# A change to a kernel

A Trainium2 kernel in raw Bass. Each change is traced through the code before it is run; then its result is given, and at the end why.

## The inputs

From the reference program:

~~~python
D_MODEL = 1024
BATCH = 1
SEQ = 256
DEPTH = 2
HEAD_DIM = 64
GROUP_HEADS = 4
GROUP_WIDTH = GROUP_HEADS * HEAD_DIM
N_GROUPS = 4
MIX_WIDTH = N_GROUPS * GROUP_WIDTH
ROPE_THETA = 10000.0
EPS = 1e-6
Q_BLOCK = 128
NEG = -1e30
MLA_Q_RANK = 192
MLA_KV_RANK = 128
MLA_NOPE = 64
MLA_ROPE = 32
MLA_V = 64
MLA_QK = MLA_NOPE + MLA_ROPE
SWA_KV_HEADS = 2
WINDOW = 128
MOBA_BLOCK = 256
MOBA_TOPK = 3
D_FF = 2816
CONV_WIDTH = 3
PLE_DIM = 256
SB_COLS = 3 * GROUP_WIDTH
MLA_COLS = MLA_Q_RANK + MLA_KV_RANK + MLA_ROPE
SWA_COLS = GROUP_WIDTH + 2 * SWA_KV_HEADS * HEAD_DIM
MOBA_COLS = 3 * GROUP_WIDTH
OFF_SB = 0
OFF_MLA = OFF_SB + SB_COLS
OFF_SWA = OFF_MLA + MLA_COLS
OFF_MOBA = OFF_SWA + SWA_COLS
N_IN = OFF_MOBA + MOBA_COLS
kernel_name = 'hybrid_parallel_head_groups_block'
_drawn_inputs = setup_inputs
def setup_inputs(seed: int = 0) -> dict:
    key = jax.random.key(seed)
    ks = jax.random.split(key, 32)
    f32 = jnp.float32
    def nrm(k, shape, fan_in):
        return jax.random.normal(k, shape, f32) * (fan_in ** -0.5)
    def gain(k, shape):
        return 1.0 + 0.05 * jax.random.normal(k, shape, f32)
    L = DEPTH
    return {
        'x': jax.random.normal(ks[0], (BATCH, SEQ, D_MODEL), f32),
        'p': jax.random.normal(ks[1], (DEPTH, BATCH, SEQ, PLE_DIM), f32),
        'positions': jnp.tile(jnp.arange(SEQ, dtype=jnp.int32)[None, :], (BATCH, 1)),
        'attn_norm': gain(ks[2], (L, D_MODEL)),
        'w_in': nrm(ks[3], (L, D_MODEL, N_IN), D_MODEL),
        'mla_q_norm': gain(ks[4], (L, MLA_Q_RANK)),
        'mla_w_uq': nrm(ks[5], (L, MLA_Q_RANK, GROUP_HEADS * MLA_QK), MLA_Q_RANK),
        'mla_kv_norm': gain(ks[6], (L, MLA_KV_RANK)),
        'mla_w_ukv': nrm(ks[7], (L, MLA_KV_RANK, GROUP_HEADS * (MLA_NOPE + MLA_V)), MLA_KV_RANK),
        'mla_q_gain': gain(ks[8], (L, MLA_QK)),
        'mla_k_gain': gain(ks[9], (L, MLA_QK)),
        'swa_q_gain': gain(ks[10], (L, HEAD_DIM)),
        'swa_k_gain': gain(ks[11], (L, HEAD_DIM)),
        'swa_sinks': 0.5 * jax.random.normal(ks[12], (L, GROUP_HEADS), f32),
        'moba_q_gain': gain(ks[13], (L, HEAD_DIM)),
        'moba_k_gain': gain(ks[14], (L, HEAD_DIM)),
        'group_norm': gain(ks[15], (L, MIX_WIDTH)),
        'w_o': nrm(ks[16], (L, MIX_WIDTH, D_MODEL), MIX_WIDTH * 2 * DEPTH),
        'ffn_norm': gain(ks[17], (L, D_MODEL)),
        'w_up': nrm(ks[18], (L, D_MODEL, 2 * D_FF), D_MODEL),
        'conv_w': nrm(ks[19], (L, CONV_WIDTH, 2 * D_FF), CONV_WIDTH),
        'conv_b': 0.01 * jax.random.normal(ks[20], (L, 2 * D_FF), f32),
        'w_down': nrm(ks[21], (L, D_FF, D_MODEL), D_FF * 2 * DEPTH),
        'ple_proj': nrm(ks[22], (L, PLE_DIM, D_MODEL), PLE_DIM * 2 * DEPTH),
        'ple_gate': nrm(ks[23], (L, D_MODEL, D_MODEL), D_MODEL),
    }
def setup_inputs(seed=0):
    import zlib
    import numpy as np
    out = dict(_drawn_inputs(seed))
    spreads = {}
    factors = {'mla_q_norm': 4.667,
     'mla_q_gain': 4.278,
     'mla_k_gain': 4.526,
     'swa_q_gain': 4.066,
     'swa_k_gain': 4.485,
     'swa_sinks': 64.0,
     'moba_q_gain': 4.8,
     'moba_k_gain': 4.567,
     'conv_b': 8.0}
    for name, (base, spread) in spreads.items():
        noise = np.random.default_rng([zlib.crc32(name.encode()), seed]).standard_normal(out[name].shape)
        drawn = base * np.exp(spread * noise) if base else spread * noise
        out[name] = __import__('jax').numpy.asarray(drawn.astype(out[name].dtype))
    for name, factor in factors.items():
        out[name] = (out[name] * factor).astype(out[name].dtype)
    return out
~~~

## The kernel

This version passes the check below. Parts that the changes do not touch are left out, as marked.

~~~python
from contextlib import ExitStack
import numpy as np
import concourse.bass as bass
from concourse import mybir
F32 = mybir.dt.float32
F32R = mybir.dt.float32r
BF16 = mybir.dt.bfloat16
I32 = mybir.dt.int32
ALU = mybir.AluOpType
ACT = mybir.ActivationFunctionType
AX = mybir.AxisListType
P = 128
D = 1024
SEQ = 256
DEPTH = 2
TT = SEQ // P
KT = D // P
# ... lines 18 to 23 left out
QR, KVR = 192, 128
NOPE, PE_DIM = 64, 32
QK = NOPE + PE_DIM
DFF = 2816
FT = DFF // P
PLE = 256
# ... lines 30 to 55 left out
STEPS = FT // 2
# ... lines 57 to 87 left out
NB = _cols(8)
# ... lines 89 to 93 left out
GROUP_ORDER = [SB, MLA, MOBA, SWA]
PER_LAYER = {
# ... lines 96 to 109 stand in the diff
}
PAIRED = (0, 2, 1, 3)
GROUPED = (0, 1, 2, 3)
EVEN_ODD = ((slice(0, HD), slice(0, H, 2)), (slice(HD, P), slice(1, H, 2)))
# ... lines 114 to 117 left out
AT_START, AT_MIDDLE, AT_GATE = (4, 5, 6, 7), (4, 6, 5, 7), (4, 5, 6, 7)
PROJ_BANKS = (4, 6, 5, 7)
def part_heads(order, part):
    if part == 1:
# ... lines 122 to 129 stand in the diff
        def sem(name):
            return ctx.enter_context(nc.semaphore(name))
# ... lines 132 to 137 left out
        hT = sb("hT", [P, KT, SEQ])
# ... lines 139 to 142 left out
        pT = sb("pT", [P, 2, SEQ])
        ng = sb("ng", [P, 2 * D])
        gcol = sb("gcol", [P, DEPTH, KT])
        rrow = sb("rrow", [P, SEQ])
# ... lines 147 to 153 stand in the diff
        causal = sb("causal", [P, P], BF16)
# ... lines 155 to 168 left out
        pr = sb("pr", [P, 2, TT, 512])
# ... lines 170 to 181 left out
        with nc.sbuf_tensor("pt_r", [P, 1536], F32R) as pt_r:
# ... lines 183 to 189 stand in the diff
            "p (t h n) -> p t h n", t=TT, h=H)
# ... lines 191 to 203 left out
        raw_landed = [sem(f"raw_landed{n}") for n in range(DEEP)]
        h_made = sem("h_made")
        l_made = sem("l_made")
        ffn_l_made = sem("ffn_l_made")
        w_used = sem("w_used")
# ... lines 209 to 214 stand in the diff
        rope_step, rope_arg, rope_sin = sem("rope_step"), sem("rope_arg"), sem("rope_sin")
        rope_done = sem("rope_done")
# ... lines 217 to 230 stand in the diff
            t, half = divmod(i, 2)
            return t, slice(half * 512, (half + 1) * 512)
# ... lines 233 to 236 left out
        def unit_done(eng, layer, u, turn=0):
            eng.wait_ge(w_used, turn * 6 + (layer * UNITS + u + 1 + RING))
# ... lines 239 to 243 left out
        def ffn_lows(layer, u):
# ... lines 245 to 252 stand in the diff
                    slot, k = u % DEEP, src.shape[1]
                    if layer or u >= DEEP:
                        sp.wait_ge(w_used, turn * 6 + (layer * UNITS + u - DEEP + 1 + RING))
# ... lines 256 to 259 left out
                def load_up(s, half, u, turn=0):
                    w = w_up[layer].rearrange("(k p) n -> p k n", p=P)
                    load(w[:, :, bass.ds(s * 256 + half * DFF, 256)], u, turn)
                def load_down(s, u, turn=0):
# ... lines 264 to 272 stand in the diff
                for s in range(LOOP_FROM):
                    for half in range(2):
                        load_up(s, half, unit_gate(s) + half)
# ... lines 276 to 282 stand in the diff
                        for half in range(2):
# ... lines 284 to 289 left out
            for i in range(4):
                t, c = quarter(i)
                sp.wait_ge(F["x_done"], 4 * (DEPTH - 1) + i + 1)
                sp.dma_start(out[0, t * P:(t + 1) * P, c], x[:, t, c]).then_inc(out_landed, 16)
            sp.wait_ge(out_landed, 16 * 4)
        @block.gpsimd
        def _(pool):
# ... lines 297 to 322 left out
            for layer in range(DEPTH):
                base = before(layer)
                def low(u, turn=0):
                    slot, n = u % DEEP, COLS[u]
                    pool.wait_ge(h_made, turn * 6 + highs(layer, u))
                    pool.tensor_tensor(wl[:, slot, 0:n], raw[:, slot, 0:n],
                                       wh[:, u % RING, 0:n].bitcast(F32), ALU.subtract
                                       ).then_inc(ffn_l_made, 1)
                def x_root(n, t):
                    pool.wait_ge(F["x_squared"], base["x_squared"] + 4 * n + 2 * t + 2)
                    chained(pool.tensor_tensor(stat(ST_X + 4 + t), stat(ST_X + 2 * t),
                                               stat(ST_X + 2 * t + 1), ALU.add))
                    chained(mean(ST_X + 4 + t, 1, D))
                    pool.tensor_tensor(stat(ST_X + 6 + t), stat(ST_X + 4 + t), neg_half[:, 0:1],
                                       ALU.pow).then_inc(F["roots"], 1)
                def group_root(n):
                    pool.wait_ge(F["group_sq"], base["group_sq"] + TT * (n + 1))
                    chained(mean(ST_G + 4 * n, TT, GW))
                    inverse_root(ST_G + 4 * n, TT).then_inc(F["roots"], 1)
                def query_scale(rs, r, width):
                    pool.tensor_scalar(stat(rs, 8).rearrange("p (t h) -> p t h", t=TT), r,
                                       width ** -0.5, 0.0, ALU.mult, ALU.add
                                       ).then_inc(F["roots"], 1)
                def heads_root(a, kh, rs, n):
                    m = TT * (H + kh)
                    pool.wait_ge(F["sums_ready"], base["sums_ready"] + n)
                    chained(mean(a, m, HD))
# ... lines 350 to 364 stand in the diff
                            return sg[:, a:a + n].unsqueeze(1).broadcast_to([P, TT, n])
# ... lines 366 to 374 left out
                inverse_root(ST_L, 4).then_inc(F["roots"], 1)
# ... lines 376 to 404 left out
        def _(act):
            act.dma_start(pos_i[:], positions.rearrange("a (t p) -> p (a t)", p=P),
                          allow_slow_non_contiguous=True).then_inc(pos_landed, 16)
            act.dma_start(gcol[:], attn_cols).then_inc(gcol_landed, 16)
            def x_square(i):
# ... lines 410 to 418 stand in the diff
                    slot, n = u % DEEP, COLS[u]
                    act.wait_ge(raw_landed[slot],
                                (turn * (6 // DEEP) + (layer * (UNITS // DEEP) + u // DEEP + 1)) * 16)
                    last = u - RING
                    while last in WHOLE:
                        last -= RING
                    act.wait_ge(w_used, turn * 6 + (layer * UNITS + last + 1 + RING))
                    act.activation(wh[:, u % RING, 0:n], raw[:, slot, 0:n], ACT.Copy
                                   ).then_inc(h_made, 1)
                def x_high(n, banks, quarters=range(4)):
# ... lines 429 to 434 stand in the diff
                        else:
                            act.wait_ge(F["xT_ready"], base["xT_ready"] + n + k + 1)
                            src = ps[:, banks[k], :].rearrange("p (k n) -> p k n", k=4)
                        act.activation(hT_h[:, c[0], c[1]], src, ACT.Copy
                                       ).then_inc(F["xT_high"], 1)
                def copied(dst, src, ready, n, done, **kw):
                    if ready == "unit":
                        unit_done(act, layer, n)
                    else:
                        act.wait_ge(F[ready], base[ready] + n)
                    act.activation(dst, src, ACT.Copy, **kw).then_inc(F[done], 1)
# ... lines 446 to 452 left out
                def exps(g, rs, den, order=PAIRED, parts=range(PARTS)):
# ... lines 454 to 457 left out
                    for part in parts:
                        act.wait_ge(F["softmax_bias"], base["softmax_bias"] + PARTS * g + part + 1)
# ... lines 460 to 462 left out
                        for i, col in enumerate(cols):
                            c = PART_COLS[part].start + i * w
                            act.activation(pb[:, c:c + w],
                                           ps[:, PART_BANKS[part], i * w:(i + 1) * w], ACT.Exp,
                                           bias=stat(NB + col), scale=stat(rs + col),
# ... lines 468 to 483 left out
                if layer:
                    act.wait_ge(F["x_done"], 4 * layer)
                    x_square(3).then_inc(F["x_squared"], 1)
# ... lines 487 to 492 left out
                if layer == 0:
                    act.wait_ge(consts_made, 12)
# ... lines 495 to 502 stand in the diff
                           "pr_ready")
                for t in range(TT):
# ... lines 505 to 512 stand in the diff
                           ps[:, 4 + t, 0:384].rearrange("p (k n) -> p k n", k=3),
# ... lines 514 to 517 left out
                for t in range(TT):
                    copied(mq[:, t].rearrange("p h n -> p (h n)"), ps[:, 4 + 2 * t, 0:H * QK],
                           "mla_up", 1 + t, "mla_up_ready")
                    copied(pr[:, 0, t, :], ps[:, 5 + 2 * t, :], "lat_T", 2, "mla_up_ready")
                act.wait_ge(F["mla_up_ready"], base["mla_up_ready"] + 4)
# ... lines 523 to 529 stand in the diff
                        mkv[:, t, :, 0:NOPE], ACT.Square).then_inc(F["squared"], 1)
                for t in range(TT):
                    rooted(v_sb[:, t, :], ps[:, t, 0:256], t, "unit", M_SB_V, "v_ready")
# ... lines 533 to 550 left out
                act.wait_ge(F["pr_ready"], base["pr_ready"] + 4)
                act.wait_ge(F["sums_ready"], base["sums_ready"] + 2)
                act.activation(rot[:], pr[:, 1], ACT.Square).then_inc(F["squared"], 1)
# ... lines 554 to 631 left out
                def mlp(s, par, this, u, turn=0):
# ... lines 633 to 635 left out
                    if not (isinstance(s, int) and s < 2):
                        act.wait_ge(F["g_low"], base["g_low"] + s - 1)
                    for half in range(2):
                        unit_done(act, layer, this + half, turn)
                        for j in range(2):
                            f = bass.ds(s * 2 + (half * FT + j), 1)
                            act.activation(cv[par][:, 2 * half + j, :],
                                           ps[:, bank + half, j * 256:(j + 1) * 256],
                                           ACT.Identity, bias=conv[:, 3, f],
                                           scale=conv[:, 2, f]).then_inc(F["tap2"], 1)
# ... lines 646 to 649 left out
                    act.activation(cv[par][:, 0:2, :], cv[par][:, 0:2, :], ACT.Silu
                                   ).then_inc(F["silu"], 1)
                    act.wait_ge(F["prod"], base["prod"] + s + 1)
                    if not (isinstance(s, int) and s < 2):
                        unit_done(act, layer, this + 2, turn)
                    act.activation(gT_h[:, par], cv[par][:, 0:2, :], ACT.Copy
# ... lines 656 to 662 stand in the diff
                    for j in range(2):
# ... lines 664 to 669 left out
                for b in range(4):
# ... lines 671 to 677 left out
                    if layer + 1 < DEPTH and b:
                        act.wait_ge(F["x_done"], base["x_done"] + b)
                        x_square(b - 1).then_inc(F["x_squared"], 1)
        @block.tensor
        def _(pe):
            pe.sem_inc(w_used, RING)
            pe.wait_ge(consts_made, 12)
            for layer in range(DEPTH):
# ... lines 686 to 695 left out
                def split_product(dst, a_h, a_l, b_h, b_l, start, stop):
                    pe.matmul(dst, a_h, b_h, start=start, stop=False, skip_group_check=True)
# ... lines 698 to 707 stand in the diff
                        if u in WHOLE:
                            mm = pe.matmul(o, hT[:, k, tok], raw[:, slot, c], start=k == 0,
                                           stop=k == KT - 1, skip_group_check=True)
                        else:
                            mm = split_product(o, hT_h[:, k, tok], hT_l[:, k, tok],
                                               wh[:, high, c], wl[:, slot, c], k == 0,
                                               k == KT - 1)
                    if t == TT - 1 and i == n - 1:
                        mm.then_inc(w_used, 1)
                def project(u, banks, col):
                    for t in range(TT):
                        project_tile(u, t, banks, col)
                def project_T(u, bank):
                    slot, high = unit(u)
                    for j in range(2):
                        for k in range(KT):
                            c = slice(k * 256 + j * P, k * 256 + (j + 1) * P)
                            mm = split_product(ps[:, bank, j * 256:(j + 1) * 256],
                                               wh[:, high, c], wl[:, slot, c], hT_h[:, k, :],
                                               hT_l[:, k, :], k == 0, k == KT - 1)
                    mm.then_inc(w_used, 1)
                def x_T(src, banks, ready, free=None, quarters=range(4)):
                    for k in quarters:
                        t, half = divmod(k, 2)
                        if free and half == 0:
# ... lines 733 to 742 stand in the diff
                                              src[:, t, c:c + P], ident[:])
                        mm.then_inc(F["xT_ready"], 1)
# ... lines 745 to 790 left out
                def pv(g, v, bank, order=PAIRED):
                    for part in range(PARTS):
                        pe.wait_ge(F["pt_ready"], base["pt_ready"] + PARTS * g + part + 1)
# ... lines 794 to 799 left out
                        for i, h in enumerate(order[part:part + 2]):
                            for k in range(TT):
                                c = PART_COLS[part].start + i * 256 + k * P
                                mm = pe.matmul(ps[:, bank, 256 + h * HD:256 + (h + 1) * HD],
                                               pt[:, c:c + P], v(h, k), start=(k == 0),
# ... lines 805 to 854 stand in the diff
                    pe.matmul(o, cT[:, 0, tok], uq[:, 0, :], start=True, stop=False)
# ... lines 856 to 863 stand in the diff
                for b in range(2):
# ... lines 865 to 880 left out
                def mla_T(t):
# ... lines 882 to 885 left out
                    mm.then_inc(F["mla_T"], 1)
                pe.wait_ge(F["v_ready"], base["v_ready"] + 2)
                pe.wait_ge(F["mla_qk"], base["mla_qk"] + 2)
# ... lines 889 to 1013 left out
                def project_p(n):
                    slot, _ = unit(U_PROJ)
                    t, half = divmod(n, 2)
                    for k in range(2):
                        c = slice(k * D + half * 512, k * D + half * 512 + 512)
                        mm = pe.matmul(ps[:, PROJ_BANKS[n], :], pT[:, k, t * P:(t + 1) * P],
                                       raw[:, slot, c], start=k == 0, stop=k == 1)
                    if n < 3:
# ... lines 1022 to 1027 stand in the diff
                pe.wait_ge(F["mix_ready"], base["mix_ready"] + 4)
                project_out(4)
# ... lines 1030 to 1123 left out
        def _(dve):
            tt, stt, ts = dve.tensor_tensor, dve.scalar_tensor_tensor, dve.tensor_scalar
# ... lines 1126 to 1135 left out
            def rope_angles():
                dve.wait_ge(pos_landed, 16)
                rope_chained(dve.tensor_copy(pos_f[:], pos_i[:]))
                dve.wait_ge(consts_made, 7)
                angle, turns = tmp[:, 128:192], tmp[:, 192:256]
                for t in range(TT):
                    rope_chained(ts(angle[:, t * 32:(t + 1) * 32], inv_freq[:], pos_f[:, t:t + 1],
                                    None, ALU.mult))
                rope_chained(ts(turns, angle, float(1.0 / (2.0 * np.pi)), MAGIC, ALU.mult,
                                ALU.add))
                rope_chained(ts(turns, turns, -MAGIC, None, ALU.add))
                for part in TWO_PI:
                    rope_chained(stt(angle, turns, -part, angle, ALU.mult, ALU.add))
                pi = 3.1415925
                rope_chained(ts(tmp[:, 0:64], angle, pi, -pi, ALU.min, ALU.max))
                rope_chained(ts(tmp[:, 64:128], tmp[:, 0:64], -1.0, None, ALU.mult))
                rope_chained(tt(tmp[:, 64:128], tmp[:, 64:128], tmp[:, 0:64], ALU.min))
                ts(tmp[:, 64:128], tmp[:, 64:128], float(np.pi / 2), None, ALU.add
                   ).then_inc(rope_arg, 1)
            def rope_tables():
                dve.wait_ge(rope_sin, 2)
                dve.tensor_copy(rope_c[:, :, 32:64], rope_c[:, :, 0:32])
                chained(ts(rope_s[:, :, 0:32], rope_s[:, :, 32:64], -1.0, None, ALU.mult))
                for a in range(2):
                    dve.tensor_copy(rope_c32[:, :, a * 16:(a + 1) * 16], rope_c[:, :, 0:32:2])
                    last = dve.tensor_copy(rope_s32[:, :, a * 16:(a + 1) * 16],
                                           rope_s[:, :, a * 32:(a + 1) * 32:2])
                last.then_inc(rope_done, 1)
                dve.wait_ge(rope_done, 1)
            def turned(layer, k):
                base = before(layer)
                t, half = divmod(k, 2)
                dve.wait_ge(F["xT_ready"], base["xT_ready"] + k + 1)
                c = slice(4 * half, 4 * half + 4)
                tt(hT[:, c, t * P:(t + 1) * P],
                   ps[:, AT_START[k], :].rearrange("p (k n) -> p k n", k=4),
                   gcol[:, layer, c].unsqueeze(2).broadcast_to([P, 4, P]), ALU.mult
                   ).then_inc(F["hT_ready"], 1)
            for layer in range(DEPTH):
                base = before(layer)
                def norm(n):
                    for i in range(4):
                        t, c = quarter(i)
                        dve.wait_ge(F["roots"], base["roots"] + 10 * n + t + 1)
                        g = ng[:, G_FFN + c.start:G_FFN + c.stop]
                        stt(hn[:, t, c], x[:, t, c], stat(ST_X + 6 + t), g, ALU.mult, ALU.mult
                            ).then_inc(F["hn_ready"], 1)
                def x_low(n, banks, quarters=range(4)):
# ... lines 1184 to 1189 stand in the diff
                        tt(hT_l[o], src, hT_h[o].bitcast(F32), ALU.subtract
# ... lines 1191 to 1203 left out
                def rotated(kh, name):
                    if kh == H:
                        tt(rot[:], rot[:], tmp2, ALU.add).then_inc(F[name], 1)
# ... lines 1207 to 1215 left out
                def low(u):
                    slot, n = u % DEEP, COLS[u]
                    dve.wait_ge(h_made, highs(layer, u))
                    tt(wl[:, slot, 0:n], raw[:, slot, 0:n], wh[:, u % RING, 0:n].bitcast(F32),
                       ALU.subtract).then_inc(l_made, 1)
# ... lines 1221 to 1240 left out
                def row_max(g, rs, order=PAIRED, sinks=None):
                    if g:
                        dve.wait_ge(F["probs_ready"], base["probs_ready"] + 8 * g)
                    for part in range(PARTS):
                        heads = part_heads(order, part)
                        def col(a):
# ... lines 1247 to 1263 left out
                def probs_out(g):
                    group_low(g)
                    dve.wait_ge(F["pv_ready"], base["pv_ready"] + g + 1)
                    for part in range(PARTS):
                        dve.wait_ge(F["probs_T"], base["probs_T"] + PARTS * g + part + 1)
# ... lines 1269 to 1275 left out
                def divided(n, bank, den, pv_n):
                    dve.wait_ge(F["pv_ready"], base["pv_ready"] + pv_n)
                    chained(dve.reciprocal(stat(RDEN, 8), stat(den, 8)))
                    tt(out_heads(n), ps[:, bank, :].rearrange("p (t h n) -> p t h n", t=TT, h=H),
                       stat(RDEN, 8).rearrange("p (t h) -> p t h", t=TT).unsqueeze(3)
                       .broadcast_to([P, TT, H, HD]), ALU.mult).then_inc(F["group_out"], 1)
                def group_norm(n):
                    dve.wait_ge(F["roots"], base["roots"] + 7 + n)
                    c = GROUP_ORDER[n] * GW
                    for t in range(TT):
                        last = stt(hn[:, t, c:c + GW], hn[:, t, c:c + GW],
                                   stat(ST_G + 4 * n + 2 + t),
                                   ng[:, G_GROUP + c:G_GROUP + c + GW], ALU.mult, ALU.mult)
# ... lines 1289 to 1309 stand in the diff
                    last = dve.tensor_reduce(stat(a, 2), rot[:, :, c:c + w], AX.X, ALU.add)
# ... lines 1311 to 1326 left out
                chained(tt(kp, pr[:, 0, :, QR + KVR:MLA_COLS],
                           sg[:, S_MLAK + NOPE:S_MLAK + QK].unsqueeze(1)
# ... lines 1329 to 1335 stand in the diff
                        v = pr[:, 0, t, c:c + w]
# ... lines 1337 to 1356 stand in the diff
                unit_done(dve, layer, M_SB_K)
                sb_rooted(slice(0, P), slice(H, H + 2), 3, 1.0)
                low(5)
# ... lines 1360 to 1370 left out
                rope32(qpe, qpe, [tmp[:, 512 + 256 * a:768 + 256 * a].rearrange(
                    "p (t h n) -> p t h n", t=TT, h=H) for a in range(2)], [P, TT, H]
                    ).then_inc(F["mla_qk"], 1)
                dve.wait_ge(F["roots"], base["roots"] + 4)
# ... lines 1375 to 1439 left out
                def add_to_x(name, unit, done):
                    for b in range(4):
# ... lines 1442 to 1446 left out
                        tt(x[:, t, c], x[:, t, c], ps[:, b, :], ALU.add).then_inc(F[done], 1)
# ... lines 1448 to 1451 left out
                def mlp(s, par):
                    bank = 4 + 2 * par
                    for tap, name, before in ((1, "tap1", "tap2"), (0, "conv_done", "tap1")):
                        d = 2 - tap
                        for i in range(4):
# ... lines 1457 to 1460 left out
                            stt(o, ps[:, bank + half, j * 256:j * 256 + SEQ - d],
                                conv[:, tap, f], o, ALU.mult, ALU.add).then_inc(F[name], 1)
                    dve.wait_ge(F["silu"], base["silu"] + s + 1)
                    dve.wait_ge(F["conv_done"], base["conv_done"] + s * 4 + 4)
                    g = cv[par][:, 0:2, :]
                    tt(g, g, cv[par][:, 2:4, :], ALU.mult).then_inc(F["prod"], 1)
# ... lines 1467 to 1472 stand in the diff
                    for j in range(2):
# ... lines 1474 to 1476 left out
                for b in range(4):
# ... lines 1478 to 1482 left out
                    tt(x[:, t, c], x[:, t, c], hn[:, t, c], ALU.add).then_inc(F["x_done"], 1)
# ... lines 1484 to 1486 left out
def kernel(x, p, positions, attn_norm, w_in, mla_q_norm, mla_w_uq, mla_kv_norm, mla_w_ukv,
# ... lines 1488 to 1491 left out
    a = {k: np.asarray(v) for k, v in locals().items() if k not in ("bacc", "run_bass_kernel_spmd")}
    norm_gains = np.concatenate([a["attn_norm"], a["ffn_norm"], a["group_norm"]], axis=1)
    attn_cols = a["attn_norm"].reshape(DEPTH, KT, P).transpose(2, 0, 1)
# ... lines 1495 to 1506 stand in the diff
                   dynamic_dma_scratch_size=1024)
    args = [nc.dram_tensor(k, v.shape, mybir.dt.from_np(v.dtype), kind="ExternalInput").ap()
            for k, v in arrays.items()]
# ... lines 1510 to 1513 left out
~~~

## The check

Each version is built for the chip and then run in the instruction-level simulator with its race detector on. The run must end, and the outputs must be finite and agree with the reference within bounds. A version can fail by a data race, a semaphore race, a deadlock, NaN or inf, wrong values, a read of memory that it has not written, or a refusal by the build. The simulator fills memory that was never written with NaN and refuses most reads of bytes that still belong to an earlier tile.

## Change 1, to the kernel above

~~~diff
--- before.py
+++ after.py
@@ -96,14 +96,14 @@
     "x_squared": 8, "roots": 12, "hn_ready": 4, "xT_ready": 12, "hT_ready": 4, "diag_made": 1, "row_root": 1,
     "xT_high": 12, "xT_low": 12, "pr_ready": 8, "squared": 7, "sums_ready": 4, "ssk_ready": 1,
     "lat_done": 2, "lat_T": 2, "cT_ready": 2, "mla_up": 2, "mla_up_ready": 4, "v_ready": 6,
-    "mla_qk": 2, "mla_T": 2, "mT_ready": 4, "conv_T": 1, "conv_ready": 1, "moba_qk": 1,
+    "mla_qk": 2, "mla_T": 2, "mT_ready": 4, "rrow_ready": 1, "moba_qk": 1,
     "moba_T": 2, "mobaT_ready": 6, "swa_qk": 1, "swa_T": 2, "swaT_ready": 6, "sbT_ready": 3,
     "scores_ready": 9, "softmax_bias": 9, "sink_arg": 3,
     "sink_exp": 1, "probs_ready": 24, "probs_T": 9, "pt_ready": 9, "pv_ready": 4,
     "group_out": 4, "group_sq": 8, "group_done": 4, "sb_z": 3, "sb_abs": 3, "sb_exp": 3,
     "sb_log": 3, "sb_soft": 3, "sp_high": 3, "sp_low": 3, "sb_minus": 3, "sb_probs": 3, "groups_T": 4, "mix_ready": 4, "mix_low": 4,
     "wo_done": 3, "x_mid": 4, "tap2": 4 * STEPS, "tap1": 4 * STEPS, "conv_done": 4 * STEPS,
-    "silu": STEPS, "prod": STEPS, "g_high": STEPS, "g_low": STEPS, "p_T": 1, "pT_ready": 1,
+    "silu": STEPS, "prod": STEPS, "g_high": STEPS, "g_low": STEPS,
     "proj_done": 3, "pp_ready": 4, "down_done": 3, "x_mlp": 4, "gate_ready": 3, "sigmoid": 4, "ple_term": 4,
     "x_done": 4, "tables": 1, "sg_landed": 16, "uq_landed": 16, "uq2_landed": 16,
     "ukv_landed": 16, "conv_landed": 16, "p_landed": 16, "ng_landed": 16,
@@ -122,8 +122,8 @@
         return slice(0, H)
     heads = order[part:part + 2]
     return slice(H + heads[0], H + heads[1] + 1, heads[1] - heads[0])
-def build(nc, x_in, p_in, positions, w_in, w_uq, w_ukv, attn_cols, norm_gains, small_gains, w_o, w_up,
-          conv_rows, w_down, ple_proj, ple_gate, out):
+def build(nc, x_in, x_cols, p_cols, positions, w_in, w_uq, w_ukv, attn_cols, norm_gains,
+          small_gains, w_o, w_up, conv_cols, w_down, ple_proj, ple_gate, out):
     with ExitStack() as ctx:
         def sb(name, shape, dt=F32):
             return ctx.enter_context(nc.sbuf_tensor(name, shape, dt))
@@ -147,7 +147,6 @@
         sg = sb("sg", [P, S_ALL])
         uq = sb("uq", [P, 2, H * QK])
         ukv = sb("ukv", [P, H * 2 * HD])
-        p_sb = sb("p_sb", [P, TT, PLE])
         conv = sb("conv", [P, 4, 2 * FT])
         ident = sb("ident", [P, P])
         ident_b = sb("ident_b", [P, P], BF16)
@@ -183,7 +182,6 @@
             pass
         pt = sb("pt", [P, 1536])
         st = sb("st", [P, ST_ALL])
-        conv_raw = sb("conv_raw", [2 * FT, 4, P])
         neg_half = sb("neg_half", [P, 16])
         ps = ctx.enter_context(nc.psum_tensor("ps", [P, 8, 512], F32))
         mk = hT[:].rearrange("p k n -> p (k n)")[:, 0:TT * H * QK].rearrange(
@@ -209,6 +207,7 @@
         x_landed = [sem(f"x_landed{t}") for t in range(TT)]
         pos_landed = sem("pos_landed")
         gcol_landed = sem("gcol_landed")
+        xT_landed = [sem(f"xT_landed{half}") for half in range(2)]
         out_landed = sem("out_landed")
         consts_made = sem("consts_made")
         signs_made = sem("signs_made")
@@ -217,14 +216,14 @@
         dve_step, pool_step = sem("dve_step"), sem("pool_step")
         F = {name: sem(name) for name in PER_LAYER}
         block = ctx.enter_context(nc.Block())
-        def load_small(eng, layer):
+        def load_gains(eng, layer):
             eng.dma_start(sg[:], small_gains[layer].partition_broadcast(P)
                           ).then_inc(F["sg_landed"], 16)
+        def load_latent(eng, layer):
             eng.dma_start(uq[:, 0, :], w_uq[layer][0:P, :]).then_inc(F["uq_landed"], 16)
             eng.dma_start(uq[0:QR - P, 1, :], w_uq[layer][P:QR, :]
                           ).then_inc(F["uq2_landed"], 16)
             eng.dma_start(ukv[:], w_ukv[layer]).then_inc(F["ukv_landed"], 16)
-            eng.dma_start(conv_raw[:], conv_rows[layer]).then_inc(F["conv_landed"], 16)
         def before(layer):
             return {name: layer * count for name, count in PER_LAYER.items()}
         def quarter(i):
@@ -245,8 +244,6 @@
             return layer * (UNITS - U_POOL) + (u + 1 - U_POOL)
         @block.sync
         def _(sp):
-            for t in range(TT):
-                sp.dma_start(x[:, t, :], x_in[0, t * P:(t + 1) * P, :]).then_inc(x_landed[t], 16)
             for layer in range(DEPTH):
                 base = before(layer)
                 def load(src, u, turn=0):
@@ -264,9 +261,18 @@
                     load(w_down[layer][bass.ds(s * 256, 256), :].rearrange(
                         "(k p) n -> p k n", p=P), u, turn)
                 for u, (c, w, k, n) in enumerate(WIN_PARTS):
+                    if layer == 0 and u in (M_MLA_A, M_MLA_B):
+                        sp.dma_start(hT[:, k:k + n, :], x_cols[:, k:k + n, :]
+                                     ).then_inc(xT_landed[u], 16)
                     load(rows(w_in, k, n)[:, :, c:c + w], u)
                     if layer == 0 and u == M_SB_Q:
-                        load_small(sp, 0)
+                        for t in range(TT):
+                            sp.dma_start(x[:, t, :], x_in[0, t * P:(t + 1) * P, :]
+                                         ).then_inc(x_landed[t], 16)
+                    if layer == 0 and u == M_SB_K:
+                        load_gains(sp, 0)
+                    if layer == 0 and u == M_SB_V:
+                        load_latent(sp, 0)
                 for n, (k, m) in enumerate(WO_ROWS):
                     load(rows(w_o, k, m), U_WO + n)
                 load(rows(ple_proj, 0, 2), U_PROJ)
@@ -276,7 +282,8 @@
                     if s > 1:
                         load_down(s - 2, unit_gate(s) + 2)
                 if layer + 1 < DEPTH:
-                    load_small(sp, layer + 1)
+                    load_gains(sp, layer + 1)
+                    load_latent(sp, layer + 1)
                 with sp.Fori(0, LOOPS) as turn:
                     for j in range(2):
                         u = unit_gate(LOOP_FROM + j)
@@ -350,15 +357,14 @@
                     chained(inverse_root(a, m))
                     r = stat(a + m, m).rearrange("p (t h) -> p t h", t=TT)
                     query_scale(rs, r[:, :, 0:H], HD)
-                for t in range(TT):
-                    x_root(0, t)
                 if layer == 0:
-                    pool.wait_ge(F["roots"], 2)
                     pool.memset(uq[QR - P:P, 1, :], 0.0).then_inc(consts_made, 1)
                     pool.wait_ge(consts_made, 13)
                     for z in (qk_sb, qk_moba, qk_swa):
                         pool.memset(z[:, 0:H, :], 0.0).then_inc(consts_made, 1)
                     pool.wait_ge(consts_made, 16)
+                for t in range(TT):
+                    x_root(0, t)
                 def make_tables():
                     for i, c in enumerate((S_SWAQ, S_SWAK, S_MOBAQ, S_MOBAK)):
                         def gain(a, n):
@@ -410,9 +416,6 @@
                 t, c = quarter(i)
                 return act.activation(hn[:, t, c], x[:, t, c], ACT.Square,
                                       accum_out=stat(ST_X + i))
-            for i in range(4):
-                act.wait_ge(x_landed[i // 2], 16)
-                x_square(i).then_inc(F["x_squared"], 1)
             for layer in range(DEPTH):
                 base = before(layer)
                 def high(u, turn=0):
@@ -429,6 +432,8 @@
                     for k in quarters:
                         t, half = divmod(k, 2)
                         c = slice(4 * half, 4 * half + 4), slice(t * P, (t + 1) * P)
+                        if n == 0 and layer == 0:
+                            c = slice(2 * k, 2 * k + 2), slice(0, SEQ)
                         if n == 0:
                             act.wait_ge(F["hT_ready"], base["hT_ready"] + k + 1)
                             src = hT[:, c[0], c[1]]
@@ -495,8 +500,13 @@
                     for o, t in ((neg_tri_r, neg_tri), (neg_ones_r, neg_ones)):
                         act.activation(o[:], t[:], ACT.Copy).then_inc(signs_made, 1)
                 high(2)
-                act.dma_start(p_sb[:], p_in[layer, 0].rearrange("(t p) n -> p t n", p=P)
-                              ).then_inc(F["p_landed"], 16)
+                if layer == 0:
+                    for i in range(4):
+                        act.wait_ge(x_landed[i // 2], 16)
+                        x_square(i).then_inc(F["x_squared"], 1)
+                act.dma_start(pT[:], p_cols[layer]).then_inc(F["p_landed"], 16)
+                act.dma_start(conv[:], conv_cols[layer]).then_inc(F["conv_landed"], 16)
+                high(3)
                 act.wait_ge(F["roots"], base["roots"] + 2)
                 for t in range(TT):
                     rooted(pr[:, 0, t, 0:MLA_COLS], ps[:, t, 0:MLA_COLS], t, "unit", M_MLA_B,
@@ -505,8 +515,6 @@
                     act.wait_ge(F["pr_ready"], base["pr_ready"] + t + 1)
                     act.activation(rot[:, t, 0:MLA_COLS], pr[:, 0, t, 0:MLA_COLS], ACT.Square
                                    ).then_inc(F["squared"], 1)
-                high(3)
-                copied(pT[:], ps[:, 6, :].rearrange("p (k n) -> p k n", k=2), "p_T", 1, "pT_ready")
                 high(4)
                 for t in range(TT):
                     copied(cT[:, :, t * P:(t + 1) * P],
@@ -523,7 +531,6 @@
                 act.wait_ge(F["sums_ready"], base["sums_ready"] + 1)
                 act.activation(rot[:, :, 0:H * QK], mq.rearrange("p t h n -> p t (h n)"),
                                ACT.Square).then_inc(F["squared"], 1)
-                act.wait_ge(F["conv_T"], base["conv_T"] + 1)
                 for t in range(TT):
                     act.activation(
                         tmp[:, t * 256:(t + 1) * 256].rearrange("p (h n) -> p h n", h=H),
@@ -656,7 +663,7 @@
                                    ).then_inc(F["g_high"], 1)
                     if not (isinstance(s, int) and s < 1) and not down_early:
                         high(u + 2, turn)
-                act.wait_ge(F["conv_ready"], base["conv_ready"] + 1)
+                act.wait_ge(F["conv_landed"], base["conv_landed"] + 16)
                 for s in range(LOOP_FROM):
                     mlp(s, s % 2, unit_gate(s), unit_gate(s + 1))
                 with act.Fori(0, LOOPS) as turn:
@@ -698,10 +705,10 @@
                     pe.matmul(dst, a_h, b_l, start=False, stop=False, skip_group_check=True)
                     return pe.matmul(dst, a_l, b_h, start=False, stop=stop,
                                      skip_group_check=True)
-                def project_tile(u, t, banks, col, quarters=None, part=None):
+                def project_tile(u, t, banks, col, after=None, part=None):
                     (slot, high), (_, w, k0, n) = unit(u), WIN_PARTS[u]
-                    if quarters is not None:
-                        pe.wait_ge(F["hT_ready"], base["hT_ready"] + 2 * t + quarters + 1)
+                    if after:
+                        pe.wait_ge(F["hT_ready"], base["hT_ready"] + after)
                     for i in part or range(n):
                         k, c, tok = k0 + i, slice(i * w, (i + 1) * w), slice(t * P, (t + 1) * P)
                         o = ps[:, banks[t], col:col + w]
@@ -733,10 +740,8 @@
                             pe.wait_ge(F[free], base[free] + 2 * t + 2)
                         if ready:
                             pe.wait_ge(F[ready[0]], base[ready[0]] + ready[1] + k + 1)
-                        elif layer:
+                        else:
                             pe.wait_ge(F["x_done"], 4 * (layer - 1) + k + 1)
-                        else:
-                            pe.wait_ge(x_landed[t], 16)
                         for j in range(4):
                             c = (4 * half + j) * P
                             mm = pe.transpose(ps[:, banks[k], j * P:(j + 1) * P],
@@ -805,50 +810,43 @@
                                                stop=(k == TT - 1), skip_group_check=True)
                     mm.then_inc(F["pv_ready"], 1)
                 if layer == 0:
-                    x_T(x, AT_START, None)
-                    project_tile(M_MLA_A, 0, (0, 1), 0, quarters=0)
-                    project_tile(M_MLA_A, 1, (0, 1), 0, quarters=0)
-                    project_tile(M_MLA_B, 0, (0, 1), 0, quarters=1)
+                    pe.sem_inc(F["xT_ready"], 4)
+                    project_tile(M_MLA_A, 0, (0, 1), 0, after=1, part=(0, 1))
+                    project_tile(M_MLA_A, 0, (0, 1), 0, after=2, part=(2, 3))
+                    project_tile(M_MLA_A, 1, (0, 1), 0)
+                    project_tile(M_MLA_B, 0, (0, 1), 0, after=3, part=(0, 1))
+                    project_tile(M_MLA_B, 0, (0, 1), 0, after=4, part=(2, 3))
+                    project_tile(M_MLA_B, 1, (0, 1), 0)
                 else:
                     x_T(x, AT_START, None, quarters=(0, 1))
-                    project_tile(M_MLA_A, 0, (0, 1), 0, quarters=0)
+                    project_tile(M_MLA_A, 0, (0, 1), 0, after=1)
                     x_T(x, AT_START, None, quarters=(2,))
-                    project_tile(M_MLA_B, 0, (0, 1), 0, quarters=1, part=(0, 1))
+                    project_tile(M_MLA_B, 0, (0, 1), 0, after=2, part=(0, 1))
                     x_T(x, AT_START, None, quarters=(3,))
                     project_tile(M_MLA_B, 0, (0, 1), 0, part=(2, 3))
-                    project_tile(M_MLA_A, 1, (0, 1), 0, quarters=0)
-                project_tile(M_MLA_B, 1, (0, 1), 0, quarters=1)
-                pe.wait_ge(F["conv_landed"], base["conv_landed"] + 16)
+                    project_tile(M_MLA_A, 1, (0, 1), 0, after=3)
+                    project_tile(M_MLA_B, 1, (0, 1), 0, after=4)
                 pe.wait_ge(F["xT_low"], base["xT_low"] + 4)
                 project_T(M_SB_Q, 2)
-                for a in range(4):
-                    mm = pe.transpose(ps[:, 7, a * 44:a * 44 + 44], conv_raw[:, a, :],
-                                      ident[0:2 * FT, 0:2 * FT])
-                mm.then_inc(F["conv_T"], 1)
                 pe.wait_ge(F["diag_made"], base["diag_made"] + 1)
                 pe.matmul(ps[:, 7, 256:512], neg_ones[:], tmp[:, 768:1024], start=True,
                           stop=True, skip_group_check=True).then_inc(F["row_root"], 1)
-                pe.wait_ge(F["p_landed"], base["p_landed"] + 16)
-                for k in range(2):
-                    for t in range(TT):
-                        mm = pe.transpose(ps[:, 6, k * 256 + t * P:k * 256 + (t + 1) * P],
-                                          p_sb[:, t, k * P:(k + 1) * P], ident[:])
-                mm.then_inc(F["p_T"], 1)
+                project_T(M_SB_K, 3)
                 for t in range(TT):
                     pe.wait_ge(F["lat_done"], base["lat_done"] + t + 1)
-                    for n, (c, w) in enumerate(((0, P), (P, QR - P), (QR, KVR))):
-                        mm = pe.transpose(ps[0:w, 4 + t, n * P:(n + 1) * P], pr[:, 0, t, c:c + w],
+                    for n, c in enumerate((0, P, QR)):
+                        mm = pe.transpose(ps[:, 4 + t, n * P:(n + 1) * P], pr[:, 0, t, c:c + P],
                                           ident[:])
                     mm.then_inc(F["lat_T"], 1)
-                project_T(M_SB_K, 3)
+                pe.wait_ge(F["pr_ready"], base["pr_ready"] + 2)
+                project(M_SB_V, (0, 1), 0)
                 if layer == 0:
                     pe.wait_ge(consts_made, 16)
                 pe.wait_ge(F["uq_landed"], base["uq_landed"] + 16)
                 pe.wait_ge(F["uq2_landed"], base["uq2_landed"] + 16)
                 pe.wait_ge(F["ukv_landed"], base["ukv_landed"] + 16)
                 pe.wait_ge(F["cT_ready"], base["cT_ready"] + 2)
-                pe.wait_ge(F["conv_ready"], base["conv_ready"] + 1)
-                pe.wait_ge(F["pT_ready"], base["pT_ready"] + 1)
+                pe.wait_ge(F["rrow_ready"], base["rrow_ready"] + 1)
                 for t in range(TT):
                     tok = slice(t * P, (t + 1) * P)
                     o = ps[:, 4 + 2 * t, 0:H * QK]
@@ -856,8 +854,6 @@
                     pe.matmul(o, cT[:, 1, tok], uq[:, 1, :], start=False, stop=True)
                     pe.matmul(ps[:, 5 + 2 * t, :], cT[:, 2, tok], ukv[:], start=True, stop=True
                               ).then_inc(F["mla_up"], 1)
-                pe.wait_ge(F["pr_ready"], base["pr_ready"] + 2)
-                project(M_SB_V, (0, 1), 0)
                 pe.wait_ge(F["sbT_ready"], base["sbT_ready"] + 3)
                 project(M_MOBA_Q, (2, 3), 0)
                 pe.wait_ge(F["mla_up_ready"], base["mla_up_ready"] + 4)
@@ -1022,6 +1018,7 @@
                         mm.then_inc(F["proj_done"], 1)
                     else:
                         mm.then_inc(w_used, 1)
+                pe.wait_ge(F["p_landed"], base["p_landed"] + 16)
                 project_p(0)
                 group_T(3)
                 project_p(1)
@@ -1184,6 +1181,8 @@
                     for k in quarters:
                         t, half = divmod(k, 2)
                         o = (slice(None), slice(4 * half, 4 * half + 4), slice(t * P, (t + 1) * P))
+                        if n == 0 and layer == 0:
+                            o = (slice(None), slice(2 * k, 2 * k + 2), slice(0, SEQ))
                         dve.wait_ge(F["xT_high"], base["xT_high"] + n + k + 1)
                         src = hT[o] if n == 0 else ps[:, banks[k], :].rearrange(
                             "p (k n) -> p k n", k=4)
@@ -1289,21 +1288,27 @@
                     last.then_inc(F["group_done"], 1)
                 if layer == 0:
                     dve.wait_ge(gcol_landed, 16)
-                    for k in range(4):
-                        turned(layer, k)
-                    rope_angles()
+                    for i in range(4):
+                        if i % 2 == 0:
+                            dve.wait_ge(xT_landed[i // 2], 16)
+                        o = hT[:, 2 * i:2 * i + 2, :]
+                        tt(o, o, gcol[:, 0, 2 * i:2 * i + 2].unsqueeze(2).broadcast_to(
+                            [P, 2, SEQ]), ALU.mult).then_inc(F["hT_ready"], 1)
+                        if i == 1:
+                            rope_angles()
                 else:
                     for k in range(2, 4):
                         turned(layer, k)
                 x_low(0, AT_START)
                 low(2)
+                if layer == 0:
+                    rope_tables()
                 dve.wait_ge(F["roots"], base["roots"] + 2)
                 for t in range(TT):
                     last = ts(tmp[:, 768 + t * P:768 + (t + 1) * P], ident[:],
                               stat(ST_X + 6 + t), -1.0, ALU.mult, ALU.mult)
                 last.then_inc(F["diag_made"], 1)
-                if layer == 0:
-                    rope_tables()
+                low(3)
                 dve.wait_ge(F["sg_landed"], base["sg_landed"] + 16)
                 dve.wait_ge(F["squared"], base["squared"] + 2)
                 for a, c, w in ((ST_L, 0, QR), (ST_L + 2, QR, KVR), (ST_PE, QR + KVR, PE_DIM)):
@@ -1329,7 +1334,7 @@
                            .broadcast_to([P, TT, PE_DIM]), ALU.mult))
                 chained(rope32(kpe[:], kp, [tmp[:, 576 + 64 * a:640 + 64 * a].rearrange(
                     "p (t n) -> p t n", t=TT) for a in range(2)], [P, TT]))
-                low(3)
+                low(4)
                 dve.wait_ge(F["roots"], base["roots"] + 3)
                 for t in range(TT):
                     for j, (c, w, g) in enumerate(((0, QR, S_QN), (QR, KVR, S_KVN))):
@@ -1337,20 +1342,16 @@
                         last = stt(v, v, stat(ST_L + 4 + 2 * j + t), sg[:, g:g + w], ALU.mult,
                                    ALU.mult)
                     last.then_inc(F["lat_done"], 1)
-                dve.wait_ge(F["conv_T"], base["conv_T"] + 1)
                 dve.wait_ge(F["row_root"], base["row_root"] + 1)
-                dve.tensor_copy(rrow[:], ps[:, 7, 256:512])
-                dve.tensor_copy(conv[:], ps[:, 7, 0:176].rearrange("p (a n) -> p a n", a=4)
-                                ).then_inc(F["conv_ready"], 1)
+                dve.tensor_copy(rrow[:], ps[:, 7, 256:512]).then_inc(F["rrow_ready"], 1)
                 def sb_rooted(rows, heads, bank, scale):
                     c = ps[rows, bank, :].rearrange("p (k n) -> p k n", k=2)
                     stt(qk_sb[rows, heads, :], c, scale,
                         rrow[rows].unsqueeze(1).broadcast_to([rows.stop - rows.start, 2, SEQ]),
                         ALU.mult, ALU.mult).then_inc(F["sbT_ready"], 1)
-                low(4)
                 if layer == 0:
                     dve.wait_ge(consts_made, 16)
-                dve.wait_ge(F["conv_ready"], base["conv_ready"] + 1)
+                dve.wait_ge(F["rrow_ready"], base["rrow_ready"] + 1)
                 unit_done(dve, layer, M_SB_Q)
                 for rows, heads in EVEN_ODD:
                     sb_rooted(rows, heads, 2, HD ** -0.5)
@@ -1467,6 +1468,7 @@
                     dve.wait_ge(F["g_high"], base["g_high"] + s + 1)
                     tt(gT_l[:, par], g, gT_h[:, par].bitcast(F32), ALU.subtract
                        ).then_inc(F["g_low"], 1)
+                dve.wait_ge(F["conv_landed"], base["conv_landed"] + 16)
                 for s in range(LOOP_FROM):
                     mlp(s, s % 2)
                 with dve.Fori(0, LOOPS) as turn:
@@ -1495,12 +1497,14 @@
     small = np.concatenate([a[n] for n in (
         "swa_q_gain", "swa_k_gain", "moba_q_gain", "moba_k_gain", "mla_q_gain", "mla_k_gain",
         "mla_q_norm", "mla_kv_norm", "swa_sinks")], axis=1)
-    taps = a["conv_w"].reshape(DEPTH, 3, 2 * FT, P).transpose(0, 2, 1, 3)
-    bias = a["conv_b"].reshape(DEPTH, 2 * FT, 1, P)
-    conv_rows = np.concatenate([taps, bias], axis=2)
-    arrays = {"x_in": a["x"], "p_in": a["p"], "positions": a["positions"], "w_in": a["w_in"],
+    taps = a["conv_w"].reshape(DEPTH, 3, 2 * FT, P).transpose(0, 3, 1, 2)
+    bias = a["conv_b"].reshape(DEPTH, 1, 2 * FT, P).transpose(0, 3, 1, 2)
+    conv_cols = np.concatenate([taps, bias], axis=2)
+    x_cols = a["x"][0].T.reshape(KT, P, SEQ).transpose(1, 0, 2)
+    p_cols = a["p"][:, 0].transpose(0, 2, 1).reshape(DEPTH, PLE // P, P, SEQ).transpose(0, 2, 1, 3)
+    arrays = {"x_in": a["x"], "x_cols": x_cols, "p_cols": p_cols, "positions": a["positions"], "w_in": a["w_in"],
               "w_uq": a["mla_w_uq"], "w_ukv": a["mla_w_ukv"], "attn_cols": attn_cols, "norm_gains": norm_gains,
-              "small_gains": small, "w_o": a["w_o"], "w_up": a["w_up"], "conv_rows": conv_rows,
+              "small_gains": small, "w_o": a["w_o"], "w_up": a["w_up"], "conv_cols": conv_cols,
               "w_down": a["w_down"], "ple_proj": a["ple_proj"], "ple_gate": a["ple_gate"]}
     arrays = {k: np.ascontiguousarray(v) for k, v in arrays.items()}
     nc = bacc.Bacc("TRN2", target_bir_lowering=False, num_devices=1,
~~~

### Trace

1. Hunks in order.
   - `PER_LAYER`: drops `conv_T`, `conv_ready`, `p_T`, `pT_ready`; adds `rrow_ready` 1.
   - `build` signature: `x_cols`, `p_cols`, `conv_cols`.
   - Buffers: `p_sb` and `conv_raw` go.
   - Semaphores: `xT_landed[0..1]`.
   - `load_small` splits into `load_gains` and `load_latent`; the conv load leaves.
   - Sync: in layer 0 `hT` halves load before units 0 and 1, `x` after M_SB_Q, gains after M_SB_K, latent weights after M_SB_V.
   - Pool: `x_root(0, t)` moves behind the memsets; the `roots` wait goes.
   - ACT: `x_square` moves behind `high(2)`; DMAs fill `pT` and `conv`; `high(3)` is earlier; the `pT` copy and `conv_T` wait go; layer 0 chunks in `x_high`; `conv_landed` wait.
   - PE: `after` counts, new layer 0 opening, conv/p transposes gone, full-width latent transposes into banks 4, 5, K and V projections earlier, `rrow_ready` and `p_landed` waits.
   - DVE: `x_low` chunks, in-place gain on `hT`, earlier `rope_angles`, `rope_tables`, `low(3)`, `low(4)`, `rrow` copy alone, `conv_landed` wait.
   - Host: new arrays.

2. Host shapes. `x[0].T` is [1024,256], reshaped (8,128,256), transposed to [128,8,256]; this matches `hT`. `p[:, 0]` becomes [2,256,256], then (2,2,128,256), then [2,128,2,256]; this matches `pT`, with feature k*128+partition. Taps [2,3,44,128] become [2,128,3,44] and the bias [2,128,1,44]; concatenated on axis 2 they give [2,128,4,44], which is `conv`. The dict order matches the `build` parameters. The SBUF sum shrinks, and the semaphore count falls by one (+2 +1 -4).

3. `xT_landed[u]` with u in (M_MLA_A, M_MLA_B): is u 0 and 1? The values are on a left-out line. The printed pipeline runs `high(2)`, `high(3)`, `high(4)` for SB_Q, SB_K, SB_V and uses the two MLA parts first, in order, against a running `w_used` count. That fits 0 and 1.

4. Layer 0 `hT`. DVE waits `xT_landed[0]` for i=0,1 (chunks 0-3) and `xT_landed[1]` for i=2,3 (chunks 4-7), each at the full 16. Each in-place multiply adds 1 to `hT_ready`. PE reads chunks 0,1 after 1, chunks 2,3 after 2, chunks 4,5 after 3 and 6,7 after 4. The token half t=1 needs no extra wait, because each chunk spans all 256 tokens. `x_high` waits `k + 1` and reads `slice(2 * k, 2 * k + 2)`, the chunk just made; `x_low` takes the same slice after `xT_high`. All 8 chunks are covered at k=3.

5. Layer 1 waits are A t0 after 1, B t0 after 2, A t1 after 3, B t1 after 4. `turned` makes quarters (t, half) in exactly that order. `w_used` increments come only at t=1, i=n-1: A then B in both layers. Banks 0 and 1 start only at k=0, and B accumulates after A. `part=(0,1)` on t=0 increments nothing. The counts hold.

6. `xT_ready` needs 12 per layer. `pe.sem_inc(F["xT_ready"], 4)` replaces four transposes' increments. Later waits look for 5 and more, and this addition precedes every later transpose on PE; no printed layer 0 reader treats 1..4 as data. `x_T` without `ready` is now called only when layer is 1, so the wait is `x_done` k+1.

7. Deadlock around `rope_tables`, now before DVE's `roots` wait. It needs `rope_sin`, whose ACT lines are left out. Could they sit behind something DVE has yet to give? Before the change DVE waited `rope_sin` before any latent sums, so the sines precede the `lat_T` copies. The remaining ACT waits ahead are `hT_ready`, `rope_arg`, `consts_made`, raw loads, `x_landed`, `w_used`, `roots` and its own `pr_ready`. `roots` comes from Pool on `x_squared`, which needs no further DVE work. PE's units 0,1 need only `hT`. `rope_angles` at i=1 needs `pos_landed` and `consts_made` 7, neither of which hangs on `hT_ready` 3. No cycle.

8. Sync order. If DEEP were as small as 2, load(2) waits for unit 0, which needs only `hT` half 0; `x` follows. load(3) waits for unit 1; gains follow. load(4) waits for unit 2, which needs `low(2)` and `xT_low` 4 and no gains; latent follows. The first gain reader on DVE sits behind `sg_landed`. Closed.

9. Split units. ACT runs `high(2)`, `high(3)`, then the latent squares and `high(4)`; DVE runs `low(2)`, `low(3)`, the sums and `low(4)`, then `lat_done`. `high(4)` needs at most unit 2 used, which PE finishes before waiting for `diag_made`. PE's K projection needs `low(3)`, V needs `low(4)`, and V stands after the `lat_done` waits, behind which DVE has already passed `low(4)`. Overwriting a `wl` slot is covered because `high` waited for a raw load that itself waited for the slot's earlier unit.

10. PSUM. K goes to bank 3, whose layer 0 readers end before `x_done` 4. V writes banks 0,1 after `pr_ready` + 2, kept in the moved lines. Bank 7 takes the row root and is read by `dve.tensor_copy(rrow[:], ps[:, 7, 256:512])`; the up projection into bank 7 waits `rrow_ready`. Banks 4,5 are freed by `cT_ready` + 2. Bank 6 has no `pT` reader now; in layer 1 its start transpose is read by `turned`, and PE waits `hT_ready` 4.

11. Full-width latent transpose: c=128 takes columns 128..255, of which 192..255 are KV values. These land in `cT[64:128, 1]`, and `uq[QR - P:P, 1, :]` is zeroed with `consts_made` 16 awaited by PE. The inputs are finite, so the product adds 0. `lat_done` follows both the Q and KV scaling.

12. Removed ACT wait on `conv_T` before writing `tmp`: ACT already waited `mla_up_ready` + 4, which stands behind PE's up projection. It guarded nothing further. Diagonal `tmp[:, 768:1024]` does not meet `tmp[:, 0:256]` of the rope work.

13. Pool memsets now run before the squares. Could `qk_sb`, `qk_moba` or `qk_swa` share bytes with `hn` or another early buffer? Their declarations are left out. They are zeroed only in layer 0 and the zeros must serve layer 1, so sharing with anything rewritten each layer would already spoil the kernel. Increment 13 now comes without the `roots` wait while others wait for 12. The constants come earlier on Pool, whose queue the Trainium skill calls strict FIFO per Q7 core, but it also warns that consecutive Pool instructions are no barrier between cores. `x_root` reads `neg_half` and is likely preceded by some constants wait in left-out lines 297 to 322; its value is unseen. A small risk remains.

14. Rewriting `pT` and `conv` in layer 1: ACT issues both DMAs after `act.wait_ge(F["x_done"], 4 * layer)`, and layer 0's `x_done` comes after the PLE term and the whole MLP. DVE waits `conv_landed` itself, ACT too, PE waits `p_landed` before `project_p(0)`. The increments of two layers cannot mix, since layer 0's 16 was awaited before. Initial writes have no earlier reader.

15. `x` lands later: ACT waits `x_landed[i // 2]`, four squares give `x_squared` 4, and `x_root` waits 2 and 4. Layer 1 keeps its old squares. DVE reaches `x` only behind `roots`.

16. No fault is established. The riskiest new access is the in-place gain on DMA-filled `hT`, closed by `dve.wait_ge(xT_landed[i // 2], 16)` and the `hT_ready` counts; what is left is the unseen Pool wait in front of the 13th constant. The forecast is a pass.

Verdict before the run: it passes the check (chance of passing: 80 in 100).

### Result

The version passed the check. It also gave the right result on a Trainium2 chip.

## Why change 1 passed

A near version read memory that it had not written, or went out of bounds:

~~~text
RuntimeError: Attempt to read data for psum tensor ps (id: 1) accessed memory that's partially uninitialized
~~~

From that version to this one:

~~~diff
--- before.py
+++ after.py
@@ -835,6 +835,6 @@
                 for t in range(TT):
                     pe.wait_ge(F["lat_done"], base["lat_done"] + t + 1)
-                    for n, (c, w) in enumerate(((0, P), (P, QR - P), (QR, KVR))):
-                        mm = pe.transpose(ps[0:w, 4 + t, n * P:(n + 1) * P], pr[:, 0, t, c:c + w],
+                    for n, c in enumerate((0, P, QR)):
+                        mm = pe.transpose(ps[:, 4 + t, n * P:(n + 1) * P], pr[:, 0, t, c:c + P],
                                           ident[:])
                     mm.then_inc(F["lat_T"], 1)
~~~

In layer 0 the old `x_T(x, AT_START, None)` wrote whole 128-partition, 512-column tiles into banks 4 to 7. Change 1 replaces it with `pe.sem_inc(F["xT_ready"], 4)`, which supplies the count and writes no PSUM. The latent transposes are now the first printed layer 0 writes to banks 4 and 5. ACT then copies `ps[:, 4 + t, 0:384]` into `cT`, on all 128 partitions.

In the near version the middle transpose has w = QR - P = 64 and writes only `ps[0:w, ...]`. Partitions 64 to 127 of columns 128 to 255 stay unwritten. The message names `ps` as "partially uninitialized" but not the reader; likely it is this copy. In the passing kernel before the change, the start transposes had filled those bytes.

The line that keeps it right is `ps[:, 4 + t, n * P:(n + 1) * P], pr[:, 0, t, c:c + P]`: three full tiles cover columns 0 to 383. The extra rows hold latent columns 192 to 255. `uq[QR - P:P, 1, :]` is zeroed and PE waits `consts_made` 16, so these finite values add 0.

The deciding rule, that every byte an ACT copy reads must have been written, comes from the check and the message. What stale PSUM would do on a chip in the near version was not run.

The trace in hindsight. Step 11 decided the values: it showed that the 64 extra rows meet zeroed weights. It did not see why the full width is needed. Step 6 treated the removed transposes as increments only, and step 10 asked when banks 4 and 5 are free, not who first writes them; so step 16 named the `hT` gain as riskiest and missed this spot. 

Step 3 (units 0 and 1), step 7 (place of the sines), step 8 (DEEP), step 9 (RING) and step 13 (Pool wait, shared bytes) rested on left-out lines or a guess. The pass settles these for the simulator. The correct chip result does not prove the Pool order that step 13 left open.

To carry over. When a change removes PSUM writes and replaces them with a bare semaphore increment, list every later read of those banks and check that the remaining writers cover all its partitions and columns. Where a tile is widened to do so, check that the extra rows are finite and meet zero weights.
